# A change to a kernel

A Trainium2 kernel in raw Bass. Each change is traced through the code before it is run; then its result is given, and at the end why.

## The inputs

From the reference program:

~~~python
D_MODEL = 1024
BATCH = 1
SEQ = 1024
DEPTH = 1
DEC_BATCH = 8
DEC_SEQ = 1
PAST_LEN = 8192
PAGE_SIZE = 128
MIX_WIDTH = D_MODEL
SSM_WIDTH = MIX_WIDTH // 2
CONV_WIDTH = MIX_WIDTH - SSM_WIDTH
SSM_GROUP = 16
N_SSM_GROUPS = SSM_WIDTH // SSM_GROUP
SSM_STATE = 64
CONV_K = 3
CONV_HEADS = 8
D_FF = 2816
IN_PROJ_WIDTH = SSM_WIDTH + 3 * CONV_WIDTH
EPS = 1e-6
DT_MIN = 1e-3
DT_MAX = 1e-1
kernel_name = "hymba_s5_shortconv_macaron_step"
~~~

The reference program's inputs, by name, type and shape:

~~~text
x_prompt: float32 [1, 1024, 1024]
x_sample: float32 [8, 1, 1024]
state_ssm_re: float32 [1, 8, 32, 64]
state_ssm_im: float32 [1, 8, 32, 64]
state_conv: float32 [1, 8, 2, 512]
ffn1_norm: float32 [1, 1024]
ffn1_w_gate: float32 [1, 1024, 2816]
ffn1_w_up: float32 [1, 1024, 2816]
ffn1_w_down: float32 [1, 2816, 1024]
mix_norm: float32 [1, 1024]
w_in: float32 [1, 1024, 2048]
ssm_lambda_re: float32 [1, 32, 64]
ssm_lambda_im: float32 [1, 32, 64]
ssm_log_dt: float32 [1, 32]
ssm_b_re: float32 [1, 32, 64, 16]
ssm_b_im: float32 [1, 32, 64, 16]
ssm_c_re: float32 [1, 32, 16, 64]
ssm_c_im: float32 [1, 32, 16, 64]
ssm_d: float32 [1, 512]
ssm_w_glu: float32 [1, 512, 512]
ssm_b_glu: float32 [1, 512]
conv_w: float32 [1, 3, 512]
w_out: float32 [1, 1024, 1024]
ffn2_norm: float32 [1, 1024]
ffn2_w_gate: float32 [1, 1024, 2816]
ffn2_w_up: float32 [1, 1024, 2816]
ffn2_w_down: float32 [1, 2816, 1024]
final_norm: float32 [1024]
~~~

## The kernel

This version passes the check below. Parts that the changes do not touch are left out, as marked.

~~~python
from contextlib import ExitStack
import numpy as np
import concourse.bass as bass
from concourse import mybir
F32 = mybir.dt.float32
F32R = mybir.dt.float32r
ALU = mybir.AluOpType
ACT = mybir.ActivationFunctionType
P = 128
D = 1024
DC = D // P
SEQ = 1024
DEC = 8
S8 = 8
NK = SEQ // S8
NT = SEQ + DEC
TB = 3
TW = NT // TB
QW = TW // 4
XN = TB * DC
FF = 2816
NF = FF // P
W = 512
WC = W // P
G = 32
GP = G // 2
C16 = 16
NS = 64
EPS = 1e-6
UC = DEC + NK + DEC
XC = DEC + 1 + NK + DEC
YC = DEC + NK
MAGIC = 12582912.0
TWO_PI = 2 * np.pi
PI_A = 6.28125
PI_B = round((TWO_PI - PI_A) * 2**19) / 2**19
PI_C = TWO_PI - PI_A - PI_B
class Unit:
    def __init__(self, slot, before):
        self.slot, self.before = slot, before
    def full(self, bank):
        return 3 * self.before + bank + 1
    def at(self, step):
        return Unit(self.slot, self.before + step)
def plan():
    units, used, weights, loaded = {}, [0, 0], {}, [0, 0, 0]
    def weigh(name, slot, times=1):
        weights[name] = (slot, loaded[slot])
        loaded[slot] += times
    def add(name, slot, weighted=False, times=1, weights_in=None):
        units[name] = Unit(slot, used[slot])
        used[slot] += times
        if weighted:
            weigh(name, slot if weights_in is None else weights_in, times)
# ... lines 55 to 78 left out
    for j in range(WC):
        add(("glu", j), j % 2, True)
    weigh("last_s", 1)
    weigh("up2_first", 2)
# ... lines 83 to 91 left out
UNITS, WEIGHTS = plan()
FIRST_UP = {"1": WEIGHTS["up1"], "2": WEIGHTS["up2_first"]}
UP = {"1": WEIGHTS["up1"][1], "2": WEIGHTS["up2_rest"][1] - 1}
GATE = {"1": WEIGHTS["gate1"][1], "2": WEIGHTS["gate2"][1]}
WEIGHTED = [("u", j) for j in range(WC)]
for _c in range(WC):
    WEIGHTED += [("xc", _c), ("gc", _c), ("gb", _c)]
WEIGHTED += [("glu", j) for j in range(WC)]
DOWN1, DOWNC, DOWNS, DOWN2 = 0, NF, NF + WC, NF + 2 * WC
ND = 2 * NF + 2 * WC
TILES = TB * DC
def down_weights(d):
    special = {NF - 1: "last1", DOWNS + WC - 1: "last_s", ND - 1: "last2"}
    return WEIGHTS[special[d]] if isinstance(d, int) and d in special else (2, d)
V_ITEMS = 2 * GP
V_BANKS = [list(range(b, min(b + 3, V_ITEMS))) for b in range(0, V_ITEMS, 3)]
Y_BANKS = [[0, 1, 2], [3, 4, 5], [6, 7]]
def hybrid_trunk(nc, a, o):
    ctx = ExitStack()
    def sb(name, shape, dt=F32, stack=ctx):
        return stack.enter_context(nc.sbuf_tensor(name, shape, dt))
    def sem(name):
        return ctx.enter_context(nc.semaphore(name))
    def dram(name, shape):
        return nc.dram_tensor(name, shape, F32, kind="Internal").ap()
    with ctx:
        HT = sb("HT", [P, DC, NT])
        RAW = sb("RAW", [P, 3, D])
        WH = sb("WH", [P, 3, D], F32R)
        WL = sb("WL", [P, 3, D], F32R)
        IDENT = sb("IDENT", [P, P])
        ONES = sb("ONES", [P, P])
        S = sb("S", [P, NT])
        T = sb("T", [P, NT])
        GAIN = sb("GAIN", [P, 3, DC])
        EPSC = sb("EPSC", [P, 1])
        CW = sb("CW", [P, 3, WC])
        BG = sb("BG", [P, WC])
        CBT = sb("CBT", [P, WC, 2 * DEC])
        VOUT = sb("VOUT", [P, WC, 16])
        SS = sb("SS", [P, S8 + 1, 2])
        RS = sb("RS", [P, S8 + 1])
        RQ = sb("RQ", [QW, 2 * TB, 4])
        LRI = sb("LRI", [P, 3, GP])
        TMP = sb("TMP", [P, 14, GP])
        AP8 = sb("AP8", [P, S8, 3, GP])
        DT = sb("DT", [32, GP])
        DM = sb("DM", [32, C16])
        st = ExitStack()
        XD = sb("XD", [DEC, D], F32, st)
        JUNK = sb("JUNK", [P, D], F32, st)
        st.close()
        WT = sb("WT", [P, GP, 2, P], F32, st)
        st.close()
        HH = sb("HH", [P, 2, NT], F32R)
        HL = sb("HL", [P, 2, NT], F32R)
        st = ExitStack()
        PROD = sb("PROD", [P, 2, GP, C16], F32, st)
        st.close()
        CARR = sb("CARR", [P, 2, P], F32, st)
        CBUF = sb("CBUF", [16, W], F32, st)
        st.close()
        R = sb("R", [P, NT])
        V = R
        st = ExitStack()
        BRAW = sb("BRAW", [P, 2, GP, C16], F32, st)
        PAR = sb("PAR", [96, P], F32, st)
        st.close()
        CS = sb("CS", [P, 2, P], F32, st)
# ... lines 161 to 164 left out
        SQ = sb("SQ", [P, NT])
        st = ExitStack()
        T0 = sb("T0", [P, GP, 2, P], F32, st)
        CB = sb("CB", [P, GP, 2, 2, P], F32, st)
        Z = sb("Z", [P, 2, 8, YC], F32, st)
        st.close()
        ZH = sb("ZH", [P, WC, NT], F32R, st)
        ZL = sb("ZL", [P, WC, NT], F32R, st)
        st.close()
        XH = sb("XH", [P, DC, NT], F32R)
        XL = sb("XL", [P, DC, NT], F32R)
        st = ExitStack()
        X = sb("X", [P, S8, D], F32, st)
        st.close()
        CA = sb("CA", [P, GP, 2, 9 * C16], F32, st)
        BD = sb("BD", [P, GP, 2, 2 * C16], F32, st)
        st2 = ExitStack()
        CL = sb("CL", [P, 2, 4, P], F32, st2)
        st2.close()
        BS = sb("BS", [P, GP, 2, P], F32, st)
# ... lines 185 to 187 left out
        KT = sb("KT", [32, GP, 15 * C16], F32, st)
        DTM = sb("DTM", [32, GP, C16], F32, st)
        st.close()
        U = sb("U", [P, G, UC], F32, st)
        XS = sb("XS", [P, 2 * GP, XC], F32, st)
        VPRE = sb("VPRE", [P, 2, NK], F32, st)
        DNEW = sb("DNEW", [P, 2, P], F32, st)
        st.close()
        ZT = sb("ZT", [P, WC, NT], F32, st)
        STO = sb("STO", [P, 4, P], F32, st)
        VO = sb("VO", [16, W], F32, st)
        st.close()
        OUT = sb("OUT", [P, 2, D], F32, st)
        GF = sb("GF", [P, D], F32, st)
        st.close()
        AB = [[ctx.enter_context(nc.psum_tensor(f"bank{s}{b}", [P, 512], F32)) for b in range(3)] for s in range(2)]
        DB = [ctx.enter_context(nc.psum_tensor(f"bank_down{b}", [P, 512], F32)) for b in range(2)]
        UD = dram("u_scratch", [W, NT])
        ZD = dram("z_scratch", [W, NT])
        CAD = dram("ca_scratch", [P, GP * 2, 9 * C16])
# ... lines 208 to 277 left out
        def cols(tb):
            return slice(tb * TW, (tb + 1) * TW)
        def ring(i):
            return (S, T)[i % 6 // 3][:, (i % 3) * TW:(i % 3 + 1) * TW]
        def x_bank(s):
            if s < 6:
                return AB[1][1 + s % 2], s - 2 if s >= 2 else None
            return AB[1][2], s - 1
        def by_dve(i):
            return i < 3 or i % 3 == 2
        vector_blocks = sum(map(by_dve, range(XN)))
        def low_count(k, i):
            mine = sum(map(by_dve, range(i + 1)))
            if by_dve(i):
                return xn_low[1], vector_blocks * k + mine
            return xn_low[0], (XN - vector_blocks) * k + i + 1 - mine
        def wait_xn(eng, k):
            eng.wait_ge(*low_count(k, XN - 2))
            eng.wait_ge(*low_count(k, XN - 1))
        def take(eng, unit, bank=0):
            if isinstance(unit.before, int) and 3 * unit.before + bank == 0:
                return
            eng.wait_ge(banks_free[unit.slot], 3 * unit.before + bank)
        def last_tile(d):
            return TILES * (d + 1)
# ... lines 303 to 305 left out
        def columns(w, n, k=DC):
            return w.rearrange("(c p) m -> p c m", p=P)[:, 0:k, n * P:(n + 1) * P] if isinstance(n, int) \
                else w.rearrange("(c p) m -> p c m", p=P)[:, 0:k, bass.ds(n * P, P)]
        def weights_of(name):
            what, j = name
            if what == "glu":
                return columns(a["ssm_w_glu"][0], j, WC)
            first = {"u": 0, "xc": W, "gb": 2 * W, "gc": 3 * W}[what] // P
            return columns(w_in, first + j)
        def down_rows(w, f):
            return w[f * P:(f + 1) * P, :] if isinstance(f, int) else w[bass.ds(f * P, P), :]
        @block.sync
        def _(sp):
            def load(slot, n, src):
                if not (isinstance(n, int) and n == 0):
                    sp.wait_ge(w_split[slot], n)
                dst = RAW[:, slot, :]
                if len(src.shape) == 3:
                    dst = dst.rearrange("p (c m) -> p c m", m=P)[:, 0:src.shape[1]]
                sp.dma_start(dst, src).then_inc(raw_full[slot], 16)
            def load_named(name):
                load(*WEIGHTS[name], weights_of(name))
            for s in range(2):
# ... lines 329 to 337 left out
            def ffn_rest(which, wg, wu, wd, down):
                with sp.Fori(1, NF - 1) as f:
                    load(0, f + GATE[which], columns(wg, f))
                    load(1, f + UP[which], columns(wu, f))
                    load(2, f + down, down_rows(wd, f))
                f = NF - 1
                load(0, f + GATE[which], columns(wg, f))
                load(1, f + UP[which], columns(wu, f))
                load(*WEIGHTS["last" + which], down_rows(wd, f))
            ffn_rest("1", a["ffn1_w_gate"][0], a["ffn1_w_up"][0], a["ffn1_w_down"][0], DOWN1)
            for j in range(2):
                load_named(("u", j))
            wait_xn(sp, 1)
            for ri, name in enumerate(("state_ssm_re", "state_ssm_im")):
                sp.dma_start(CARR[:, ri, :], a[name][0].rearrange("b (g e) p -> (b g) (e p)", e=2)).then_inc(carr_in, 16)
            sp.dma_start(CBUF[:, :], a["state_conv"][0].rearrange("b r c -> (b r) c")).then_inc(carr_in, 16)
            def store_u(j):
                unit = UNITS[("u", j)]
                sp.wait_ge(banks_free[unit.slot], unit.full(2))
                sp.dma_start(UD[j * P:(j + 1) * P, :], (S, T)[j % 2][:, :]).then_inc(u_out[j], 16)
            load_named(("u", 2))
            load(2, DOWNC, down_rows(a["w_out"][0], WC))
            load_named(("u", 3))
            store_u(0)
            load_named(("xc", 0))
            store_u(1)
            load_named(("gc", 0))
            store_u(2)
            load_named(("gb", 0))
            store_u(3)
            for j in range(WC):
                sp.wait_ge(u_out[j], 16)
            sp.wait_ge(u_zero, 1)
            ug = UD.rearrange("(g c) n -> c g n", c=C16)
            for s in range(S8):
                sp.dma_start(U[s * C16:(s + 1) * C16, :, DEC:DEC + NK], ug[:, :, s * NK:(s + 1) * NK]).then_inc(u_in, 16)
            with nc.allow_non_contiguous_dma(reason="32 bytes a row, small"):
                sp.dma_start(U[0:C16, :, 0:DEC], ug[:, :, SEQ:NT]).then_inc(u_in, 16)
                sp.dma_start(U[P - C16:P, :, DEC + NK:UC], ug[:, :, SEQ:NT]).then_inc(u_in, 16)
            sp.wait_ge(dt_k, 1)
            for s in range(S8):
                for g2 in range(2):
                    sp.dma_start(T0D[s * C16:(s + 1) * C16, :, g2, :],
                                 KT[g2 * C16:(g2 + 1) * C16, :, (7 - s) * C16:(7 - s) * C16 + P]).then_inc(t0_out, 16)
            for c in range(1, WC):
                for what in ("xc", "gc", "gb"):
                    load_named((what, c))
                load(2, DOWNC + c, down_rows(a["w_out"][0], WC + c))
            load_named(("glu", 0))
            last = UNITS[("gb", 3)]
            sp.wait_ge(banks_full[last.slot], last.full(2))
            sp.wait_ge(t0_out, 16 * 16)
            sp.wait_ge(ca_out, 16)
            for j in range(WC):
                q = slice(4 * j, 4 * j + 4)
                sp.dma_start(T0[:, q], T0D[:, q]).then_inc(y_tab[j], 16)
                for g2 in range(2):
                    half = slice(g2 * NS, (g2 + 1) * NS)
                    sp.dma_start(CB[half, q, :, g2, :].rearrange("p g r n -> p (g r) n"),
                                 CAD[half, 8 * j:8 * j + 8, C16:]).then_inc(y_tab[j], 16)
            load_named(("glu", 1))
            for j in range(WC):
                unit = UNITS[("y", j)]
                sp.wait_ge(banks_free[unit.slot], unit.full(2))
                zg = ZD[j * P:(j + 1) * P, :].rearrange("(g c) n -> c g n", c=C16)
                for t in range(S8):
                    sp.dma_start(zg[:, :, t * NK:(t + 1) * NK],
                                 Z[t * C16:(t + 1) * C16, j % 2, :, DEC:YC]).then_inc(z_out[j], 16)
                with nc.allow_non_contiguous_dma(reason="32 bytes a row, small"):
                    sp.dma_start(zg[:, :, SEQ:NT], Z[0:C16, j % 2, :, 0:DEC]).then_inc(z_out[j], 16)
            unit = UNITS["states"]
            sp.wait_ge(banks_full[unit.slot], unit.full(2))
            for j in range(WC):
                sp.wait_ge(z_out[j], 16 * 9)
                sp.dma_start(ZT[:, j, :], ZD[j * P:(j + 1) * P, :]).then_inc(zt_in[j], 16)
            load(2, DOWNS, down_rows(a["w_out"][0], 0))
            sp.wait_ge(st_out, 2)
            for ri, (ps, ss) in enumerate((("re_prompt", "re_sample"), ("im_prompt", "im_sample"))):
                sp.dma_start(o[ps][0, 0].rearrange("(g e) p -> g (e p)", e=2), STO[0:GP, 2 + ri, :]).then_inc(small_out, 16)
                sp.dma_start(o[ss][0].rearrange("b (g e) p -> (b g) (e p)", e=2), STO[:, ri, :]).then_inc(small_out, 16)
            sp.dma_start(o["conv_sample"][0, :, 1, :], VO[0:DEC, :]).then_inc(small_out, 16)
            sp.dma_start(o["conv_prompt"][0, 0], VO[DEC:DEC + 2, :]).then_inc(small_out, 16)
            for j in range(2, WC):
                load_named(("glu", j))
                load(2, DOWNS + j - 1, down_rows(a["w_out"][0], j - 1))
            load(*WEIGHTS["gate2"], columns(a["ffn2_w_gate"][0], 0))
            load(*WEIGHTS["last_s"], down_rows(a["w_out"][0], 3))
            load(*WEIGHTS["up2_first"], columns(a["ffn2_w_up"][0], 0))
# ... lines 426 to 439 left out
        def _(pe):
            def product3(out, wh, wl, xh, xl, first, last):
                pe.matmul(out, wh, xh, start=first, stop=False)
                pe.matmul(out, wh, xl, start=False, stop=False)
                return pe.matmul(out, wl, xh, start=False, stop=last)
            def bank_wait(unit, b):
                if isinstance(unit.before, int) and unit.before == 0:
                    return
                pe.wait_ge(banks_free[unit.slot], 3 * unit.before + b - 2)
            def down_tile(d, par, tb, j):
                slot = down_weights(d)[0]
                tile = TILES * d + DC * tb + j
                if isinstance(d, int) and d == 0 and tb == 0 and j < 2:
                    pe.wait_ge(par_free, 3)
                else:
                    pe.wait_ge(down_free, tile - 1)
                out = DB[(DC * tb + j) % 2][:, 0:TW]
                m = slice(j * P, (j + 1) * P)
                product3(out, WH[:, slot, m], WL[:, slot, m], HH[:, par, cols(tb)], HL[:, par, cols(tb)], True, True
                         ).then_inc(down_full, 1)
            def down_start(d):
                slot, n = down_weights(d)
                pe.wait_ge(w_split[slot], n + 1)
            def down_block(d, par, tb):
                pe.wait_ge(h_ready, 3 * d + tb + 1)
                for j in range(DC):
                    down_tile(d, par, tb, j)
# ... lines 467 to 486 left out
            def project_two(units, weights, k, after):
                for tb in range(TB):
                    for unit in units:
                        bank_wait(unit, tb)
                    for group in (((0, 1),) if k > 0 and tb < TB - 1 else ((0,), (1,))):
                        if tb == 0:
                            for n in group:
# ... lines 494 to 507 left out
            def norm_sums(free, k, tb):
                pe.wait_ge(banks_free[free.slot], free.full(tb))
                pe.wait_ge(acc_done, (DC - 1) * (TB * (k - 1) + tb + 1))
                for q in range(4):
                    at = tb * TW + q * QW
                    last = pe.matmul(AB[1][tb][0:QW, TW + q:TW + q + 1], R[:, at:at + QW], ONES[:, 0:1],
                                     start=True, stop=True)
                last.then_inc(sums_done, 1)
            def norm_spread(k, tb):
                for q in range(4):
                    at = tb * TW + q * QW
                    pe.wait_ge(diag_done, 4 * (TB * (k - 1) + tb) + q + 1)
                    last = pe.matmul(AB[1][tb][:, q * QW:(q + 1) * QW], ONES[0:QW, :], R[0:QW, at:at + QW],
                                     start=True, stop=True)
                last.then_inc(spread_full, 1)
            def last_down(d, free, k):
                down_start(d)
                for tb in range(TB):
                    pe.wait_ge(h_ready, 3 * d + tb + 1)
                    for j in range(DC):
                        down_tile(d, d % 2, tb, j)
                        if tb > 0 and j == 4:
                            norm_sums(free, k, tb - 1)
                        if tb == 1 and j == DC - 1:
                            norm_spread(k, 0)
                return {(0, 1, 2): lambda: norm_spread(k, 1), (0, 1, 5): lambda: norm_sums(free, k, 2),
                        (1, 1, 1): lambda: norm_spread(k, 2)}
# ... lines 535 to 539 left out
                def step(f, par):
                    project(ug.at(f), (0, f + GATE[which]))
                    project(uu.at(f), (1, f + UP[which]), down=(f + (down - 1), par))
# ... lines 543 to 549 left out
            def x_transpose(s):
                pe.wait_ge(x_in[s], 16)
                for h in range(2):
                    if s > 0:
                        pe.wait_ge(xt_free, 2 * s + h - 1)
                    for c in range(4 * h, 4 * h + 4):
                        m = slice(c * P, (c + 1) * P)
                        if s < S8:
                            last = pe.transpose(DB[h][:, (c % 4) * P:(c % 4 + 1) * P], X[:, s, m], IDENT[:, :])
                        else:
                            last = pe.transpose(DB[h][:, (c % 4) * DEC:(c % 4 + 1) * DEC], XD[:, m], IDENT[0:DEC, 0:DEC])
                    last.then_inc(xt_full, 1)
            def x_spread(s):
                m = P if s < S8 else DEC
                bank, earlier = x_bank(s)
                if earlier is not None:
                    pe.wait_ge(spread_free, earlier + 1)
                pe.wait_ge(diag_x, s + 1)
                pe.matmul(bank[:, 0:m], ONES[0:m, :], R[0:m, s * P:s * P + m], start=True, stop=True
                          ).then_inc(spread_full, 1)
            def x_next(transposes, spreads):
                for s in transposes:
                    x_transpose(s)
                for s in spreads:
                    x_spread(s)
            def parameters():
                pe.wait_ge(par_set, 3)
                pe.wait_ge(xt_free, 2 * (S8 + 1))
                pe.transpose(DB[0][:, 0:96], PAR[:, :], IDENT[0:96, 0:96]).then_inc(par_full, 1)
                pe.wait_ge(c_in, 64)
                for ri in range(2):
                    if ri == 1:
                        pe.wait_ge(par_free, 1)
                    for q in range(4):
                        last = pe.transpose(DB[1 - ri][:, q * P:(q + 1) * P], CL[:, ri, q, :], IDENT[:, :])
                    last.then_inc(par_full, 1)
# ... lines 586 to 623 left out
            for c in range(WC):
                project(UNITS[("xc", c)], WEIGHTS[("xc", c)])
                project(UNITS[("gc", c)], WEIGHTS[("gc", c)], down=None if c == 0 else (DOWNC + c - 1, (c - 1) % 2))
                project(UNITS[("gb", c)], WEIGHTS[("gb", c)])
                if c == 0:
                    pe.wait_ge(u_in, 16 * 10)
                    for n, items in enumerate(V_BANKS):
# ... lines 631 to 638 left out
                        last.then_inc(banks_full[unit.slot], 2 if n == len(V_BANKS) - 1 else 1)
            d = DOWNC + 3
            down_start(d)
            down_block(d, d % 2, 0)
# ... lines 643 to 672 left out
            for j in range(WC):
                project(UNITS[("glu", j)], WEIGHTS[("glu", j)], ZH, ZL, WC, x_wait=zw if j == 0 else None)
                if j >= 1:
                    down_start(DOWNS + j - 1)
                    for tb in range(TB):
                        down_block(DOWNS + j - 1, (j - 1) % 2, tb)
            after = last_down(DOWNS + 3, UNITS[("glu", 3)], 2)
            ffn("2", DOWN2, 2, after, None)
            d = DOWN2 + NF - 1
# ... lines 682 to 695 left out
        def _(act):
            def split_hi(slot, n, k=DC, unit=None, down=None):
                act.wait_ge(raw_full[slot], (n + 1) * 16)
                if unit is not None:
                    act.wait_ge(banks_full[unit.slot], unit.full(2))
                if down is not None:
                    act.wait_ge(down_full, last_tile(down))
                act.activation(WH[:, slot, 0:k * P], RAW[:, slot, 0:k * P], ACT.Copy).then_inc(w_hi[slot], 1)
            def h_hi(d, par, tb, wait):
                act.wait_ge(*wait)
                if not (isinstance(d, int) and d < 2):
                    act.wait_ge(down_full, TILES * (d - 1))
                act.activation(HH[:, par, cols(tb)], T[:, cols(tb)], ACT.Copy).then_inc(hi_done, 1)
            def upper(k, i):
                tb, c = divmod(i, DC)
                act.wait_ge(xn_tmp, XN * k + i + 1)
                act.activation(XH[:, c, cols(tb)], ring(i), ACT.Copy).then_inc(xn_hi, 1)
            def spread(n, columns, src):
                act.wait_ge(spread_full, n + 1)
                act.activation(R[:, columns], src, ACT.Copy).then_inc(spread_free, 1)
            def norm(k, d, free_unit):
                def squares(tb, first, last):
                    for c in range(first, last):
                        i = DC * tb + c
                        act.wait_ge(down_free, TILES * d + DC * tb + c + 1)
                        if i >= 3:
                            block, q = divmod(i - 3, DC)
                            act.wait_ge(acc_done, (DC - 1) * (TB * (k - 1) + block) + max(q, 1))
                        act.activation(SQ[:, (i % 3) * TW:(i % 3 + 1) * TW], HT[:, c, cols(tb)], ACT.Square
                                       ).then_inc(sq_done, 1)
                def root(tb):
                    n = TB * (k - 1) + tb
                    act.wait_ge(sums_done, n + 1)
                    act.activation(RQ[:, n, :], AB[1][tb][0:QW, TW:TW + 4], ACT.Sqrt, bias=EPSC[0:QW, :],
                                   scale=1.0 / D).then_inc(rt_done, 1)
                def spread_block(tb):
                    spread(S8 + 1 + TB * (k - 1) + tb, cols(tb), AB[1][tb][:, 0:TW])
                def uppers(first, last):
                    for i in range(first, last):
                        upper(k, i)
# ... lines 736 to 753 left out
            def ffn(which, down):
                ug, uu = UNITS["gate" + which], UNITS["up" + which]
                wg, wu = GATE[which], UP[which]
                def silu(f, blocks=range(TB)):
                    for tb in blocks:
                        act.wait_ge(banks_full[0], ug.at(f).full(tb))
                        if not (isinstance(f, int) and f == 0):
                            act.wait_ge(banks_free[1], uu.at(f - 1).full(tb))
                        else:
                            take(act, ug, tb)
                            wait_xn(act, 0 if down == 0 else 2)
                        act.activation(S[:, cols(tb)], AB[0][tb][:, 0:TW], ACT.Silu).then_inc(banks_free[0], 1)
                def uppers(f, par):
                    for tb in range(TB):
                        h_hi(f + down, par, tb, (banks_free[1], uu.at(f).full(tb)))
                def step(f, par):
                    split_hi(1, f + wu, unit=uu.at(f - 1))
                    if isinstance(f, int) and f == 1:
                        split_hi(2, down) if down == 0 else split_hi(2, down, down=down - 1)
                    else:
                        split_hi(2, f + (down - 1), down=f + (down - 2))
                    silu(f)
                    split_hi(0, f + (wg + 1), unit=ug.at(f))
                    uppers(f, par)
                silu(0, (0, 1))
                split_hi(0, wg + 1, unit=ug)
                silu(0, (2,))
                uppers(0, 0)
# ... lines 782 to 794 left out
                f = NF - 1
                split_hi(1, f + wu, unit=uu.at(f - 1))
                split_hi(2, f + (down - 1), down=f + (down - 2))
                silu(f)
                split_hi(0, WEIGHTS["last" + which][1], unit=ug.at(f))
                uppers(f, 1)
            act.wait_ge(const_done, 3)
            def x_rms(s):
                src, m = (X[:, s, :], P) if s < S8 else (XD[:, :], DEC)
                act.wait_ge(x_in[s], 16)
                if s > 0:
                    act.wait_ge(sq_x, s)
                act.activation(JUNK[0:m, :], src, ACT.Square, accum_out=SS[0:m, s, 0:1]).then_inc(sq_x, 1)
                act.wait_ge(sq_x, s + 1)
                act.activation(RS[0:m, s:s + 1], SS[0:m, s, 0:1], ACT.Sqrt, bias=EPSC[0:m, :], scale=1.0 / D
                               ).then_inc(sqrt_x, 1)
            def x_spread(s):
                m = P if s < S8 else DEC
                spread(s, slice(s * P, s * P + m), x_bank(s)[0][:, 0:m])
            x_rms(0)
            x_rms(1)
            x_spread(0)
            split_hi(0, 0)
            for s in range(2, 4):
                x_rms(s)
# ... lines 820 to 823 left out
            x_spread(3)
            split_hi(1, 0)
            x_rms(5)
            x_rms(6)
# ... lines 828 to 837 left out
            ffn("1", DOWN1)
            split_hi(*WEIGHTS[("u", 0)], down=DOWN1 + NF - 2)
            split_hi(*WEIGHTS[("u", 1)], unit=UNITS["up1"].at(NF - 1))
            act.wait_ge(disc_p, 4)
            norm(1, NF - 1, [UNITS["gate1"].at(NF - 1), UNITS["up1"].at(NF - 1)])
            def evict(unit, tb, dst):
                act.wait_ge(banks_full[unit.slot], unit.full(tb))
                take(act, unit, tb)
                act.activation(dst[:, cols(tb)], AB[unit.slot][tb][:, 0:TW], ACT.Copy).then_inc(banks_free[unit.slot], 1)
            def next_split(name):
                i = WEIGHTED.index(name)
                slot, number = WEIGHTS[name]
                before = [w for w in WEIGHTED[:i] if WEIGHTS[w][0] == slot]
                k = WC if name[0] == "glu" else DC
                split_hi(slot, number, k, unit=UNITS[before[-1]])
            for j in range(WC):
                unit = UNITS[("u", j)]
# ... lines 855 to 857 left out
                if j == 0:
                    split_hi(*WEIGHTS[("u", 2)], down=DOWN1 + NF - 1)
                    wait_xn(act, 1)
                for tb in range(TB):
                    evict(unit, tb, dst)
                if j == 0:
                    split_hi(2, DOWNC, unit=unit)
                else:
                    next_split(WEIGHTED[j + 2])
            act.wait_ge(down_full, last_tile(DOWN1 + NF - 1))
            for n in range(12):
# ... lines 869 to 888 left out
            act.activation(CBT[:, :, :].rearrange("p j n -> p (j n)"), AB[unit.slot][0][:, 0:64], ACT.Copy
                           ).then_inc(banks_free[unit.slot], 3)
            for c in range(WC):
                names = [("xc", c), ("gc", c), ("gb", c)]
                i = WEIGHTED.index(names[0])
                unit = UNITS[names[0]]
                if c == 0:
                    act.wait_ge(u_out[2], 16)
                    act.wait_ge(u_out[3], 16)
                else:
                    act.wait_ge(banks_free[UNITS[("gc", c - 1)].slot], UNITS[("gc", c - 1)].full(2))
                for tb in range(TB):
                    evict(unit, tb, S)
                next_split(WEIGHTED[i + 2])
                next_split(WEIGHTED[i + 3])
                unit = UNITS[("gb", c)]
                if c == 0:
                    act.wait_ge(xs_zero, 1)
                    for n, items in enumerate(V_BANKS):
                        vu, b = UNITS[("v", n // 3)], n % 3
                        act.wait_ge(banks_full[vu.slot], vu.full(b))
                        take(act, vu, b)
                        src = AB[vu.slot][b][:, 0:len(items) * YC].rearrange("p (q n) -> p q n", n=YC)
                        act.activation(XS[:, items[0]:items[-1] + 1, DEC + 1:XC], src, ACT.Copy
                                       ).then_inc(banks_free[vu.slot], 2 if n == len(V_BANKS) - 1 else 1)
                for tb in range(TB):
                    h_hi(DOWNC + c, c % 2, tb, (banks_free[unit.slot], unit.full(tb)))
                next_split(WEIGHTED[i + 4])
                if c >= 1:
                    split_hi(2, DOWNC + c, down=DOWNC + c - 1)
            for j in range(WC):
                unit = UNITS[("y", j)]
                if j >= 2:
                    act.wait_ge(z_out[j - 2], 16 * 9)
                for b, items in enumerate(Y_BANKS):
                    act.wait_ge(banks_full[unit.slot], unit.full(b))
                    take(act, unit, b)
                    act.activation(Z[:, j % 2, items[0]:items[-1] + 1, :].rearrange("p g n -> p (g n)"),
                                   AB[unit.slot][b][:, 0:len(items) * YC], ACT.Gelu_apprx_tanh
                                   ).then_inc(banks_free[unit.slot], 1)
            unit = UNITS["states"]
            act.wait_ge(banks_full[unit.slot], unit.full(2))
            take(act, unit)
            act.activation(STO[:, 0:2, :].rearrange("p r n -> p (r n)"), AB[unit.slot][0][:, 0:2 * P], ACT.Copy)
            act.activation(STO[0:GP, 2:4, :].rearrange("p r n -> p (r n)"), AB[unit.slot][0][0:GP, 2 * P:4 * P], ACT.Copy
                           ).then_inc(banks_free[unit.slot], 3)
            act.wait_ge(banks_free[unit.slot], unit.full(2))
            act.nop().then_inc(st_out, 1)
            unit = UNITS["vout"]
            act.wait_ge(banks_full[unit.slot], unit.full(2))
            take(act, unit)
            act.activation(VO[:, :], AB[unit.slot][0][0:16, :], ACT.Copy).then_inc(banks_free[unit.slot], 3)
            act.wait_ge(banks_free[unit.slot], unit.full(2))
            act.nop().then_inc(st_out, 1)
            y3 = UNITS[("y", 3)]
            for tb in range(TB):
                for j in range(WC):
# ... lines 946 to 948 left out
                    act.activation(ZH[:, j, cols(tb)], ZT[:, j, cols(tb)], ACT.Copy).then_inc(z_hi, 1)
            split_hi(2, DOWNS, down=DOWNS - 1)
            for j in range(WC):
                unit = UNITS[("glu", j)]
                for tb in range(TB):
                    act.wait_ge(banks_full[unit.slot], unit.full(tb))
# ... lines 955 to 961 left out
                if j < 2:
                    next_split(("glu", j + 2))
                if j == 3:
                    split_hi(*WEIGHTS["last_s"], unit=UNITS[("glu", 3)])
                if j >= 1:
                    split_hi(2, DOWNS + j, down=DOWNS + j - 1)
                if j == 2:
                    split_hi(*WEIGHTS["gate2"], unit=UNITS[("glu", 2)])
            norm(2, DOWNS + 3, [UNITS[("glu", 3)]])
            ffn("2", DOWN2)
            act.wait_ge(h_ready, 3 * ND)
# ... lines 973 to 985 left out
        def _(dve):
            def f(t):
                return t.bitcast(F32)
            def split_lo(slot, n, k=DC):
                dve.wait_ge(w_hi[slot], n + 1)
                dve.tensor_tensor(WL[:, slot, 0:k * P], RAW[:, slot, 0:k * P], f(WH[:, slot, 0:k * P]), ALU.subtract
                                  ).then_inc(w_split[slot], 1)
            def h_lo(d, par, tb):
                dve.wait_ge(hi_done, 3 * d + tb + 1)
                dve.tensor_tensor(HL[:, par, cols(tb)], T[:, cols(tb)], f(HH[:, par, cols(tb)]), ALU.subtract
                                  ).then_inc(h_ready, 1)
            def add_tile(d, tb, j, scale):
                dve.wait_ge(down_full, TILES * d + DC * tb + j + 1)
                ht = HT[:, j, cols(tb)]
                if scale == 1.0:
                    ins = dve.tensor_tensor(ht, DB[(DC * tb + j) % 2][:, 0:TW], ht, ALU.add)
                else:
                    ins = dve.scalar_tensor_tensor(ht, DB[(DC * tb + j) % 2][:, 0:TW], scale, ht, ALU.mult, ALU.add)
                ins.then_inc(down_free, 1)
            def add_block(d, tb, scale=0.5):
                for j in range(DC):
                    add_tile(d, tb, j, scale)
            def scaled(k, i):
                tb, c = divmod(i, DC)
                if i >= 6:
                    dve.wait_ge(*low_count(k, i - 6))
                dve.scalar_tensor_tensor(ring(i), HT[:, c, cols(tb)], GAIN[:, k, c:c + 1], R[:, cols(tb)], ALU.mult,
                                         ALU.mult).then_inc(xn_tmp, 1)
            def lower(k, i):
                tb, c = divmod(i, DC)
                dve.wait_ge(xn_hi, XN * k + i + 1)
                dve.tensor_tensor(XL[:, c, cols(tb)], ring(i), f(XH[:, c, cols(tb)]), ALU.subtract
                                  ).then_inc(xn_low[1], 1)
            def normalised(k, tb, after={}):
                for i in range(DC * tb, DC * (tb + 1) + 1):
                    if i < DC * (tb + 1):
                        scaled(k, i)
                    if i > DC * tb and by_dve(i - 1):
                        lower(k, i - 1)
                    if i in after:
                        after[i]()
            def norm(k, d, scale, splits=()):
                def diagonals(tb):
                    n = TB * (k - 1) + tb
                    dve.wait_ge(rt_done, n + 1)
                    dve.reciprocal(RQ[:, n, :], RQ[:, n, :]).then_inc(rcp_done, 1)
                    dve.wait_ge(rcp_done, n + 1)
                    for q in range(4):
                        at = tb * TW + q * QW
                        dve.tensor_scalar(R[0:QW, at:at + QW], IDENT[0:QW, 0:QW], RQ[:, n, q:q + 1], None, ALU.mult
                                          ).then_inc(diag_done, 1)
                for tb in range(TB):
                    for j in range(DC):
                        add_tile(d, tb, j, scale)
                        if tb == 1 and j == 5:
                            diagonals(0)
                    if tb == 0:
                        for name in splits:
                            split_lo(*WEIGHTS[name])
                dve.wait_ge(h_ready, 3 * d + 3)
                for tb in range(TB):
# ... lines 1047 to 1050 left out
            def ffn(which, down):
                ug, uu = UNITS["gate" + which], UNITS["up" + which]
                wg, wu = GATE[which], UP[which]
                def mul(n, tb):
                    if isinstance(n, int) and n == 0:
                        take(dve, uu, tb)
                    dve.wait_ge(banks_full[1], uu.at(n).full(tb))
                    dve.wait_ge(banks_free[0], ug.at(n).full(tb))
                    if not (isinstance(n, int) and n == 0):
                        dve.wait_ge(h_ready, 3 * (n + (down - 1)) + tb + 1)
                    else:
                        wait_xn(dve, 0 if down == 0 else 2)
                    dve.tensor_tensor(T[:, cols(tb)], AB[1][tb][:, 0:TW], S[:, cols(tb)], ALU.mult
                                      ).then_inc(banks_free[1], 1)
                def step(n, par):
                    split_lo(1, n + wu)
                    split_lo(2, n + (down - 1))
                    for tb in range(TB):
                        add_block(n + (down - 1), tb)
                        mul(n, tb)
                        if tb == 0:
                            split_lo(0, n + (wg + 1))
                    for tb in range(TB):
                        h_lo(n + down, par, tb)
                for tb in range(TB):
                    if tb == 2:
                        split_lo(0, wg + 1)
                    mul(0, tb)
                for tb in range(TB):
                    h_lo(down, 0, tb)
                if down == 0:
                    parameters()
# ... lines 1083 to 1090 left out
                n = NF - 1
                split_lo(1, n + wu)
                split_lo(2, n + down - 1)
                for tb in range(TB):
                    add_block(n + down - 1, tb)
                    mul(n, tb)
                    if tb == 0:
                        split_lo(*WEIGHTS["last" + which])
                    else:
                        h_lo(n + down, 1, tb - 1)
                h_lo(n + down, 1, TB - 1)
            def parameters():
                dve.wait_ge(par_full, 1)
# ... lines 1104 to 1117 left out
            def x_tile(s):
                for h in range(2):
                    dve.wait_ge(xt_full, 2 * s + h + 1)
                    m = P if s < S8 else DEC
                    dve.tensor_copy(HT[:, 4 * h:4 * h + 4, s * P:s * P + m],
                                    DB[h][:, 0:4 * m].rearrange("p (c n) -> p c n", n=m)).then_inc(xt_free, 1)
                dve.wait_ge(sqrt_x, s + 1)
                dve.reciprocal(RS[0:m, s:s + 1], RS[0:m, s:s + 1]).then_inc(rcp_x, 1)
                dve.wait_ge(rcp_x, s + 1)
                dve.tensor_scalar(R[0:m, s * P:s * P + m], IDENT[0:m, 0:m], RS[0:m, s:s + 1], None, ALU.mult
                                  ).then_inc(diag_x, 1)
            def x_scaled(tb, last_tile):
                if tb == 0:
                    dve.wait_ge(gain_in, 48)
                dve.wait_ge(spread_free, last_tile + 1)
                dve.wait_ge(xt_free, 2 * last_tile + 2)
                normalised(0, tb)
            x_tile(0)
            x_tile(1)
            split_lo(0, 0)
            for s in range(2, 4):
                x_tile(s)
            x_scaled(0, 2)
            x_tile(4)
            split_lo(1, 0)
            x_tile(5)
            x_tile(6)
# ... lines 1145 to 1149 left out
            norm(1, DOWN1 + NF - 1, 0.5, [("u", 0), ("u", 1)])
            def next_lo(name):
                split_lo(*WEIGHTS[name], WC if name[0] == "glu" else DC)
            for j in range(WC):
                next_lo(WEIGHTED[j + 2])
                if j == 0:
                    split_lo(2, DOWNC)
            unit = UNITS[("tab", 3)]
            dve.wait_ge(banks_free[unit.slot], unit.full(2))
# ... lines 1159 to 1166 left out
            def step_done(ins):
                steps[0] += 1
                ins.then_inc(conv_step, 1)
                dve.wait_ge(conv_step, steps[0])
            def taps(k):
                return CW[:, k, c:c + 1]
            for c in range(WC):
                i = WEIGHTED.index(("xc", c))
                xu, gu, bu = UNITS[("xc", c)], UNITS[("gc", c)], UNITS[("gb", c)]
                if c == 0:
                    dve.wait_ge(banks_full[vb.slot], vb.full(2))
                for tb in range(TB):
                    if c > 0:
                        add_block(DOWNC + c - 1, tb, 1.0)
                    dve.wait_ge(banks_full[gu.slot], gu.full(tb))
                    dve.wait_ge(banks_free[xu.slot], xu.full(tb))
                    if c > 0:
                        dve.wait_ge(h_ready, 3 * (DOWNC + c - 1) + 3)
                    take(dve, gu, tb)
                    dve.tensor_tensor(V[:, cols(tb)], AB[gu.slot][tb][:, 0:TW], S[:, cols(tb)], ALU.mult
                                      ).then_inc(banks_free[gu.slot], 1)
                    if tb == 0:
                        next_lo(WEIGHTED[i + 2])
                next_lo(WEIGHTED[i + 3])
                dve.wait_ge(banks_free[gu.slot], gu.full(2))
                if c == 0:
                    dve.wait_ge(u_out[3], 16)
                    dve.wait_ge(banks_free[vb.slot], vb.full(2))
                    dve.wait_ge(xs_zero, 1)
                step_done(dve.tensor_copy(VPRE[:, :, 1:NK],
                                          V[:, 6 * NK:SEQ].rearrange("p (s k) -> p s k", k=NK)[:, :, 0:NK - 1]))
                step_done(dve.tensor_copy(VOUT[:, c, 0:DEC], V[:, SEQ:NT]))
                step_done(dve.tensor_copy(VOUT[:, c, DEC:DEC + 2],
                                          V[:, 6 * NK:SEQ].rearrange("p (s k) -> p s k", k=NK)[:, :, NK - 1]))
                step_done(dve.tensor_scalar(T[:, :], V[:, :], taps(2), None, ALU.mult))
                def tap(dst, src, k):
                    step_done(dve.scalar_tensor_tensor(dst, src, taps(k), dst, ALU.mult, ALU.add))
                tap(T[:, NK:SEQ], V[:, 0:SEQ - NK], 1)
                tap(T[:, 0:NK], VPRE[:, 1, :], 1)
                tap(T[:, 2 * NK:SEQ], V[:, 0:SEQ - 2 * NK], 0)
                tap(T[:, 0:2 * NK], VPRE[:, :, :].rearrange("p s k -> p (s k)"), 0)
                buf = CBT[:, c, :].rearrange("p (b r) -> p b r", r=2)
                tap(T[:, SEQ:NT], buf[:, :, 1], 1)
                tap(T[:, SEQ:NT], buf[:, :, 0], 0)
                for tb in range(TB):
                    dve.wait_ge(banks_full[bu.slot], bu.full(tb))
                    take(dve, bu, tb)
                    dve.tensor_tensor(T[:, cols(tb)], AB[bu.slot][tb][:, 0:TW], T[:, cols(tb)], ALU.mult
                                      ).then_inc(banks_free[bu.slot], 1)
                for tb in range(TB):
                    h_lo(DOWNC + c, c % 2, tb)
                next_lo(WEIGHTED[i + 4])
                if c >= 1:
                    split_lo(2, DOWNC + c)
            for tb in range(TB):
                add_block(DOWNC + 3, tb, 1.0)
            for tb in range(TB):
                for j in range(WC):
                    dve.wait_ge(z_hi, WC * tb + j + 1)
                    dve.tensor_tensor(ZL[:, j, cols(tb)], ZT[:, j, cols(tb)], f(ZH[:, j, cols(tb)]), ALU.subtract
                                      ).then_inc(z_ready, 1)
            split_lo(2, DOWNS)
            for j in range(WC):
                unit = UNITS[("glu", j)]
                for tb in range(TB):
                    dve.wait_ge(banks_free[unit.slot], unit.full(tb))
                    dve.wait_ge(h_ready, 3 * (DOWNS + j - 1) + tb + 1)
                    dve.tensor_tensor(T[:, cols(tb)], S[:, cols(tb)], ZT[:, j, cols(tb)], ALU.mult
                                      ).then_inc(gate_done, 1)
                for tb in range(TB):
                    h_lo(DOWNS + j, j % 2, tb)
                if j < 2:
                    next_lo(("glu", j + 2))
                if j >= 1:
                    for tb in range(TB):
                        add_block(DOWNS + j - 1, tb, 1.0)
                        if tb == 0 and j == 3:
                            split_lo(*WEIGHTS["last_s"])
                    split_lo(2, DOWNS + j)
                if j == 2:
                    split_lo(*WEIGHTS["gate2"])
            norm(2, DOWNS + 3, 1.0)
            ffn("2", DOWN2)
            for tb in range(TB):
# ... lines 1251 to 1272 left out
            def chain(ins):
                count[0] += 1
                ins.then_inc(pool_step, 1)
                pool.wait_ge(pool_step, count[0])
# ... lines 1277 to 1290 left out
            def lower(k, first, last):
                for i in range(first, last):
                    if by_dve(i):
                        continue
                    tb, c = divmod(i, DC)
                    pool.wait_ge(xn_hi, XN * k + i + 1)
                    pool.tensor_tensor(XL[:, c, cols(tb)], ring(i), XH[:, c, cols(tb)].bitcast(F32), ALU.subtract
                                       ).then_inc(xn_low[0], 1)
                pool.wait_ge(*low_count(k, last - 1 if not by_dve(last - 1) else last - 2))
# ... lines 1300 to 1334 left out
            def tt(out, x, y, op):
                chain(pool.tensor_tensor(out, x, y, op))
            def ts(out, x, s1, op1, s2=None, op2=None):
                if op2 is None:
                    chain(pool.tensor_scalar(out, x, s1, None, op1))
                else:
                    chain(pool.tensor_scalar(out, x, s1, s2, op1, op2))
# ... lines 1342 to 1378 left out
            def over(x, n=C16):
                return x.rearrange("p (g o) -> p g o", o=1).broadcast_to([P, GP, n])
# ... lines 1381 to 1383 left out
            def bs(ri, s):
                return BS[:, :, ri, s * C16:(s + 1) * C16]
            def ca(ri, j):
                return CA[:, :, ri, j * C16:(j + 1) * C16]
            def rotate(out_r, out_i, in_r, in_i, cr, ci, sign):
                tt(D1, in_r, over(cr), ALU.mult)
                tt(D2, in_i, over(ci), ALU.mult)
                tt(out_r, D1, D2, ALU.subtract if sign == 1 else ALU.add)
                tt(D1, in_i, over(cr), ALU.mult)
                tt(D2, in_r, over(ci), ALU.mult)
                tt(out_i, D1, D2, ALU.add if sign == 1 else ALU.subtract)
# ... lines 1395 to 1404 left out
            def square_of(x, out_r, out_i):
                tt(t(0), x[0], x[0], ALU.mult)
                tt(t(1), x[1], x[1], ALU.mult)
                tt(t(2), x[0], x[1], ALU.mult)
                tt(out_r, t(0), t(1), ALU.subtract)
                tt(out_i, t(2), t(2), ALU.add)
# ... lines 1411 to 1453 left out
            def power(i, what, n, both):
                x = (AP8[:, i, what, :] if i >= 0 else t({0: 12, 1: 13, 2: 11}[what]))
                x = x.rearrange("p (r g o) -> p r g o", r=1, o=1)
                return x.broadcast_to([P, 2, GP, n]) if both else x[:, 0].broadcast_to([P, GP, n])
            def advance(dst, src, i, n):
                t1, t2 = ST1[:, :, :, 0:n], ST2[:, :, :, 0:n]
                halves = (slice(0, GP), slice(GP, 2 * GP))
                src4 = src.rearrange("p (r g) n -> p r g n", r=2)
                dst4 = dst.rearrange("p (r g) n -> p r g n", r=2)
                pool.tensor_tensor(t1, src4, power(i, 0, n, True), ALU.mult).then_inc(pool_step, 1)
                pool.tensor_tensor(t2[:, 0], src[:, halves[1], :], power(i, 2, n, False), ALU.mult).then_inc(pool_step, 1)
                count[0] += 2
                tt(t2[:, 1], src[:, halves[0], :], power(i, 1, n, False), ALU.mult)
                tt(dst4, dst4, t1, ALU.add)
                tt(dst4, dst4, t2, ALU.add)
# ... lines 1469 to 1487 left out
_OUTS = [("y_prompt", (1, SEQ, D)), ("y_sample", (DEC, 1, D)), ("re_prompt", (1, 1, G, NS)), ("im_prompt", (1, 1, G, NS)),
         ("conv_prompt", (1, 1, 2, W)), ("re_sample", (1, DEC, G, NS)), ("im_sample", (1, DEC, G, NS)),
         ("conv_sample", (1, DEC, 2, W))]
def kernel(**inputs):
# ... lines 1492 to 1495 left out
    for name, value in inputs.items():
        arrays["in_" + name] = np.ascontiguousarray(value)
        ins[name] = nc.dram_tensor("in_" + name, arrays["in_" + name].shape, F32, kind="ExternalInput").ap()
    for name, shape in _OUTS:
        outs[name] = nc.dram_tensor("out_" + name, shape, F32, kind="ExternalOutput").ap()
# ... lines 1501 to 1504 left out
~~~

## The check

Each version is built for the chip and then run in the instruction-level simulator with its race detector on. The run must end, and the outputs must be finite and agree with the reference within bounds. A version can fail by a data race, a semaphore race, a deadlock, NaN or inf, wrong values, a read of memory that it has not written, or a refusal by the build. The simulator fills memory that was never written with NaN and refuses most reads of bytes that still belong to an earlier tile.

## Change 1, to the kernel above

~~~diff
--- before.py
+++ after.py
@@ -384,6 +384,7 @@
                     load_named((what, c))
                 load(2, DOWNC + c, down_rows(a["w_out"][0], WC + c))
             load_named(("glu", 0))
+            load_named(("glu", 1))
             last = UNITS[("gb", 3)]
             sp.wait_ge(banks_full[last.slot], last.full(2))
             sp.wait_ge(t0_out, 16 * 16)
@@ -395,7 +396,6 @@
                     half = slice(g2 * NS, (g2 + 1) * NS)
                     sp.dma_start(CB[half, q, :, g2, :].rearrange("p g r n -> p (g r) n"),
                                  CAD[half, 8 * j:8 * j + 8, C16:]).then_inc(y_tab[j], 16)
-            load_named(("glu", 1))
             for j in range(WC):
                 unit = UNITS[("y", j)]
                 sp.wait_ge(banks_free[unit.slot], unit.full(2))
@@ -913,9 +913,9 @@
                                        ).then_inc(banks_free[vu.slot], 2 if n == len(V_BANKS) - 1 else 1)
                 for tb in range(TB):
                     h_hi(DOWNC + c, c % 2, tb, (banks_free[unit.slot], unit.full(tb)))
+                    if tb == 0 and c >= 1:
+                        split_hi(2, DOWNC + c, down=DOWNC + c - 1)
                 next_split(WEIGHTED[i + 4])
-                if c >= 1:
-                    split_hi(2, DOWNC + c, down=DOWNC + c - 1)
             for j in range(WC):
                 unit = UNITS[("y", j)]
                 if j >= 2:
@@ -1213,13 +1213,17 @@
                     take(dve, bu, tb)
                     dve.tensor_tensor(T[:, cols(tb)], AB[bu.slot][tb][:, 0:TW], T[:, cols(tb)], ALU.mult
                                       ).then_inc(banks_free[bu.slot], 1)
-                for tb in range(TB):
-                    h_lo(DOWNC + c, c % 2, tb)
-                next_lo(WEIGHTED[i + 4])
-                if c >= 1:
-                    split_lo(2, DOWNC + c)
+                    if tb == 1 and c >= 1:
+                        split_lo(2, DOWNC + c)
+                    if tb >= 1:
+                        h_lo(DOWNC + c, c % 2, tb - 1)
+                h_lo(DOWNC + c, c % 2, TB - 1)
+                if c < WC - 1:
+                    next_lo(WEIGHTED[i + 4])
             for tb in range(TB):
                 add_block(DOWNC + 3, tb, 1.0)
+                if tb == 0:
+                    next_lo(("glu", 1))
             for tb in range(TB):
                 for j in range(WC):
                     dve.wait_ge(z_hi, WC * tb + j + 1)
~~~

### Trace

1. The diff, in order.
 - SP: `load_named(("glu", 1))` moves ahead of the `T0`/`CB` table DMAs. It touches RAW slot 1, `w_split[1]` and `raw_full[1]`.
 - SP: the old position after those DMAs is removed.
 - ACT, loop over c: `split_hi(2, DOWNC + c, down=DOWNC + c - 1)` moves from after `next_split(WEIGHTED[i + 4])` to after `h_hi` of tb 0. It touches WH slot 2, `w_hi[2]` and `down_full`.
 - DVE, loop over c: the `h_lo` calls move into the gb multiply loop, one block late, and `split_lo(2, DOWNC + c)` goes in at tb 1. They touch T, HL, WL slot 2, `banks_free`, `h_ready` and `w_split[2]`.
 - DVE: for c = 3 the split of glu 1 moves behind `add_block(DOWNC + 3, 0)`. It touches WL slot 1.

2. SP load of glu 1. Could it overwrite RAW while it is still read, or stall the table DMAs? `load` waits `w_split[slot] >= n`, and that increment comes from `split_lo`, which itself waited on `w_hi`. Both readers of the old RAW contents have then finished. The index i for c = 3 is 4 + 9 = 13, so gb 3 is entry 15, glu 0 is 16 and glu 1 is 17. Every named weight before glu 0 must be split before the gb 3 matmuls finish. SP already waits on those at `banks_full[last.slot], last.full(2)`. The wait for the split of whichever earlier weight shares slot 1 adds no new dependence, so the load closes.

3. ACT `split_hi` for c = 1, 2, 3. WH slot 2 may be rewritten only after PE has finished down step DOWNC + c - 1. The argument `down=DOWNC + c - 1` makes ACT wait `down_full >= TILES * (DOWNC + c)`. PE issues those tiles with `project(UNITS[("gc", c)], ..., down=(DOWNC + c - 1, ...))`, before gb c. DVE adds all three blocks in its gc loop, before its first gb multiply. By the time `h_hi` tb 0 passes, `down_full` has been reached. RAW comes from `load(2, DOWNC + c)`, which needs `w_split[2] >= DOWNC + c`. For c = 1 that is the `split_lo(2, DOWNC)` in the u loop, and for c = 2 it is the split at tb 1 of c = 1. No cycle arises there.

4. DVE at c = 1, tb by tb. At tb 0 it multiplies and frees gb bank 0. At tb 1 it multiplies, then `split_lo(2, DOWNC + 1)` waits on `w_hi[2]`, supplied by ACT after `h_hi` tb 0, which needs only gb bank 0. Then `h_lo` of block 0 waits `hi_done >= 3 * DOWNC + 4`, also supplied. At tb 2 it multiplies, then does `h_lo` of block 1, and after the loop block 2. Before `h_hi` tb 0, ACT passes the evictions of xc and `next_split` of i + 2 and i + 3. None of these needs gb bank 2 freed. The middle trips hold.

5. DVE at c = 0, where ACT has more work. `if tb >= 1: h_lo(DOWNC + c, c % 2, tb - 1)` has no `c >= 1` guard. At tb = 1, DVE has freed gb banks 0 and 1 and stands at `dve.wait_ge(hi_done, 3 * d + tb + 1)` with d = DOWNC = 22, so the value is 67. Only ACT's `h_hi(DOWNC, 0, 0, ...)` supplies it. What does ACT do before that call?

6. ACT at c = 0 runs `for n, items in enumerate(V_BANKS)` first. `V_ITEMS = 2 * GP = 32`, so the starts 0, 3, ..., 30 give 11 banks. `UNITS[("v", n // 3)]` gives units v0 to v3, with the last adding 2 on its second bank. Each bank needs `banks_full[vu.slot] >= vu.full(b)` and then `take(act, vu, b)`, which is `banks_free[vu.slot] >= 3 * vu.before + b`. All 11 evictions stand ahead of `h_hi` tb 0 on ACT's in-order stream.

7. Can a v unit depend on gb bank 2? PE issues `project(UNITS[("gb", c)], ...)` and then the V matmuls. Let gb 0 have `before` = B in its slot. The next unit in that slot has `before` at least B + 1. At its bank 0, `take` asks for `banks_free >= 3B + 3`, which is exactly `gb.full(2)`. DVE has raised the count only to 3B + 2, since the third increment follows the tb = 2 multiply. PE's `bank_wait` form gives the same bound, 3(B + 1) + 2 - 2 = 3B + 3, for bank 2.

8. Slots of the v units. Their `add` calls are in the left-out part of `plan`. Only two slots exist (`used = [0, 0]`, `AB` with s in range(2)). The printed code splits V into four three-bank units looked up through `vu.slot`; u and glu alternate by `j % 2`. Four units over two sets of banks fit alternation, which would put two of them in gb 0's slot. All four would have to sit in the other slot to avoid the dependence. The assignment itself is not shown.

9. The cycle with such a unit: DVE at `h_lo` block 0 waits for `hi_done`, ACT waits in the V eviction for `banks_free` to reach 3B + 3, and that increment is DVE's own tb = 2 multiply, behind the wait. Could another increment fill the count? ACT's own V evictions in gb's slot come only after that `take`, and they are the only others on it at that time. PE is stopped too, at bank 2 of that unit or behind it. In the old order, DVE finished all three multiplies first, so `gb.full(2)` was reached before `h_lo` was met. The move removes that property. The Trainium skill's page on PSUM calls the ScalarE and VectorE queues strict FIFO, so nothing can slip past either wait.

10. The remaining places. glu 1's low part: `split_lo` waits for w_hi, whose `split_hi` waited for the previous same-slot unit's `banks_full`, so WL's old readers are gone. `add_block(DOWNC + 3, 0)` needs PE's `down_block(d, d % 2, 0)`, which needs `w_split[2]` (DVE, tb 1) and `h_ready` block 0, both earlier on DVE. Neither waits on glu 1. WL slot 2 at tb 1 follows w_hi, which followed `down_full`. HL writes follow `hi_done`, whose `h_hi` waited `TILES * (d - 1)`. T blocks are disjoint by `cols(tb)`, and `h_lo` of tb - 1 reads a block that the multiply of tb does not write. No race shows.

11. Weighing. The glu load and the slot 2 splits hold. The early `h_lo` at c = 0 meets ACT's V evictions and closes a cycle as soon as one v unit shares gb 0's slot. In that case the stall occurs on every schedule, before any later moved line matters. The forecast is a deadlock, with the unseen slot assignment as the one reservation.

Verdict before the run: it deadlocks (chance of passing: 8 in 100).

### Result

The version deadlocked.

~~~text
DeadlockException: Deadlock detected!
simulate(): machine quiescent with 42 timeline(s) still parked — deadlock:
  core 0 I-10716: parked on SemWait { wait: SyncWait { sync_type: semaphore, id: 102, ant_name: Some("banks_free_0"), wait_mode: sem_ge_imm, wait_value: Some(93), wait_reg: None }, receive_overhead_ns: 8 }
  core 0 I-162: parked on SemWait { wait: SyncWait { sync_type: semaphore, id: 110, ant_name: Some("w_split_0"), wait_mode: sem_ge_imm, wait_value: Some(27), wait_reg: None }, receive_overhead_ns: 0 }
  core 0 I-2849: parked on SemWait { wait: SyncWait { sync_type: semaphore, id: 102, ant_name: Some("banks_free_0"), wait_mode: sem_ge_imm, wait_value: Some(87), wait_reg: None }, receive_overhead_ns: 29 }
[cut]
~~~

## Trying a fix

Steps 5 to 9 found this. The wait on `banks_free_0` for 87 fits their 3B + 3 with B = 28, likely gb 0. SP's wait on `w_split_0` for 27 likely needs gc 1's split, behind `h_lo`. Only c = 0 needs all multiplies first; the list is cut.

~~~diff
--- before.py
+++ after.py
@@ -1216,7 +1216,8 @@
                     if tb == 1 and c >= 1:
                         split_lo(2, DOWNC + c)
-                    if tb >= 1:
+                    if tb >= 1 and c >= 1:
                         h_lo(DOWNC + c, c % 2, tb - 1)
-                h_lo(DOWNC + c, c % 2, TB - 1)
+                for tb in range(TB - 1 if c >= 1 else 0, TB):
+                    h_lo(DOWNC + c, c % 2, tb)
                 if c < WC - 1:
                     next_lo(WEIGHTED[i + 4])
~~~

At c = 0 DVE now frees all three gb banks before it waits on `hi_done`, so ACT's V evictions can finish and reach `h_hi`. Each c still gives three `h_ready` increments in block order, so the counts stand. The interleaving for c = 1 to 3, the slot 2 splits and the glu 1 move stay. The risk is a second fault there that the stall hid, though the printed waits show no cycle. Chance of passing: 89 in 100.

The patched version passed the check.

The run confirms that calling every c = 0 `h_lo` after the three multiplies removes the stall in the simulator; the patched version was not run on a chip. The patch cures the fault and gives up the early `h_lo` at c = 0 alone. B = 28 for gb 0 and the reading of `w_split_0` rest on left-out lines of `plan`, as the try's "likely" says. No hunk was tested alone.

## Why change 1 failed

The deciding rule comes from the code: an in-order stream cannot reach an increment that stands behind its own wait. Before the change, DVE finished all three gb multiplies before its first `h_lo`, which protected ACT's V evictions. The Trainium skill's PSUM page calls the ScalarE and VectorE queues strict FIFO, so a chip would hang too (not run).

The trace in hindsight. The forecast was right. Steps 5 to 7 and 9 decided it, and their numbers hold when recounted. Step 8's "fit alternation" is a guess over left-out `plan` lines. The patched version changes only where c = 0 calls `h_lo` and passes, which supports a v unit sharing gb 0's slot. The same pass bears out, in the simulator, what steps 2, 3, 4 and 10 hold: the early glu 1 load, the slot 2 splits, the early `h_lo` at c = 1 to 3 and the later glu 1 split all remain in the patched version.

To carry over. When a wait is moved into a loop that also frees banks, walk the trip where the supplying engine has extra work first, and check whether that work needs a free that now stands behind the moved wait.
